# A change to a kernel

A Trainium2 kernel in raw Bass. Each change is traced through the code before it is run; then its result is given, and at the end why.

## The inputs

From the reference program:

~~~python
D_MODEL = 1024
BATCH = 1
SEQ = 256
DEPTH = 2
GRID_W = 64
CTX_LEN = 256
RMS_EPS = 1e-6
ROPE_BASE = 10000.0
FNET_GROUPS = 4
FNET_GROUP_DIM = 64
FNET_WIDTH = FNET_GROUPS * FNET_GROUP_DIM
NA_HEADS = 12
NA_HEAD_DIM = 64
NA_WIDTH = NA_HEADS * NA_HEAD_DIM
NA_KH = 8
NA_KW = 16
NA_KEYW = 2 * NA_KW
NA_NCB = GRID_W // NA_KW
AB_IN = FNET_WIDTH + 3 * NA_WIDTH
AB_OUT = FNET_WIDTH + NA_WIDTH
RET_HEADS = 4
RET_DK = D_MODEL // RET_HEADS
RET_DV = 2 * RET_DK
RET_QK = RET_HEADS * RET_DK
RET_V = RET_HEADS * RET_DV
RET_IN = 2 * RET_QK + 2 * RET_V
RET_CHUNK = 128
N_EXPERTS = 16
N_GROUPS = 4
EXPERTS_PER_GROUP = N_EXPERTS // N_GROUPS
TOP_K = 2
D_EXPERT = D_MODEL // 2
DEPTH_2 = 1
EPS = 1e-6
ATTN_GROUPS = ((128, 1), (512, 4), (2048, 16))
N_GROUPS_2 = 3
HEADS_PER_GROUP = 8
HEAD_DIM = 64
ATTN_WIDTH = HEADS_PER_GROUP * HEAD_DIM
N_ATTN_HEADS = N_GROUPS_2 * HEADS_PER_GROUP
ATTN_QKV_COLS = N_GROUPS_2 * 3 * ATTN_WIDTH
NUM_BUCKETS = 32
REL_MAX_DISTANCE = 1024
def setup_inputs(seed=0):
    out = dict(first_inputs(seed))
    for name, value in second_inputs(seed + 1).items():
        if name != "x":
            out[name + "_2"] = value
    return out
def setup_inputs(seed=0):
    import zlib
    import numpy as np
    out = dict(_drawn_inputs(seed))
    spreads = {}
    factors = {'na_rpb': 8.0,
     'norm_w_2': 3.946,
     'q_norm_w_2': 8.0,
     'k_norm_w_2': 8.0,
     'rel_bias_2': 3.478,
     'lb_fwd_2': 3.077,
     'lb_bwd_2': 3.207,
     'hg_norm_w_2': 8.0}
    for name, (base, spread) in spreads.items():
        noise = np.random.default_rng([zlib.crc32(name.encode()), seed]).standard_normal(out[name].shape)
        drawn = base * np.exp(spread * noise) if base else spread * noise
        out[name] = jnp.asarray(drawn.astype(out[name].dtype))
    for name, factor in factors.items():
        out[name] = (out[name] * factor).astype(out[name].dtype)
    return out
~~~

## The kernel

This version passes the check below. Parts that the changes do not touch are left out, as marked.

~~~python
from contextlib import ExitStack
import numpy as np
import concourse.bass as bass
# ... lines 4 to 9 stand in the diff
ACT = mybir.ActivationFunctionType
AX = mybir.AxisListType
P = 128
D = 1024
KT = D // P
SEQ = 256
T = 2 * SEQ
CTX, LAT = slice(0, SEQ), slice(SEQ, T)
SLOTS = 3
BLK = 4096
BIG = 1e30
EPS = 1e-6
GRID_W = 64
ROWS = SEQ // GRID_W
NA_H = 12
# ... lines 25 to 29 left out
EXPERTS = 16
# ... lines 31 to 35 left out
CH = 32
NCH = SEQ // CH
B_ADA = 0
B_MIX = B_ADA + 24
B_MIXO = B_MIX + 5
B_MOE0 = B_MIXO + 2
B_RET = B_MOE0 + 48
B_RETO = B_RET + 12
B_MOE1 = B_RETO + 4
# ... lines 45 to 52 left out
def columns(*parts):
    at, out = 0, {}
# ... lines 55 to 58 left out
CST, CST_N = columns(("ident", P), ("ones", P), ("ones64", P), ("flip", P), ("flip64", P), ("tri", P), ("iota", P), ("tie", 16), ("tok", 8), ("row1", 16))
CA, CA_N = columns(("dft64", 2 * P), ("cos", 2 * SEQ), ("msin", 2 * SEQ), ("keep8", GRID_W), ("shut8", GRID_W))
# ... lines 61 to 63 left out
SM, SM_N = columns(("c2", 2 * KT), ("ada_b", 96), ("norm_g", 4 * KT), ("final_g", KT), ("norm_w2", KT),
# ... lines 65 to 72 left out
def constants():
# ... lines 74 to 87 left out
    ca = np.zeros((P, CA_N), f)
    w64 = 2 * np.pi * np.outer(np.arange(64), np.arange(64)) / 64
    same = (i128[:, None] // 64 == i128[None] // 64)
    ca[:, CA["dft64"]] = np.concatenate([np.tile(np.cos(w64), (2, 2)) * same, np.tile(np.sin(w64), (2, 2)) * same], 1)
# ... lines 92 to 123 left out
    sel = np.zeros((EXPERTS, EXPERTS, P), f)
    sel[np.arange(EXPERTS), np.arange(EXPERTS)] = 1
    return dict(cst=cst, ca=ca, cb=cb, cc=cc, sel=sel.reshape(EXPERTS, EXPERTS * P))
def build(nc, w_all, h0, smalls, rpb, cst_d, ca_d, cb_d, cc_d, sel_d, toep_d, xtok_d, y_d, out_d):
    ctx = ExitStack()
    with ctx:
        def sb(name, cols):
            return ctx.enter_context(nc.sbuf_tensor(name, [P, cols], F32))
        def sem(name):
            return ctx.enter_context(nc.semaphore(name))
        ps = ctx.enter_context(nc.psum_tensor("ps", [P, 8, 512], F32))
        ring = sb("ring", SLOTS * BLK)
        hT = sb("hT", KT * T)[:, :].rearrange("p (k t) -> p k t", k=KT)
        XT = sb("XT", KT * T)[:, :].rearrange("p (k t) -> p k t", k=KT)
        cst = sb("cst", CST_N)
        sm = sb("sm", SM_N)
        c2s = sb("c2s", 2 * KT)
        modc = sb("modc", 2 * 96)[:, :].rearrange("p (l m s) -> p l m s", l=2, s=2)
        gains = sb("gains", 4 * 2 * KT)[:, :].rearrange("p (n m s) -> p n m s", n=4, s=2)
        inv_rms = sb("inv_rms", T)
# ... lines 144 to 150 stand in the diff
        ident = cst[:, CST["ident"]]
# ... lines 152 to 184 stand in the diff
        gR = area(14336, 4096).rearrange("p (m t) -> p m t", m=16)
        cb = area(18432, CB_N)
        decayT = area(21504, 2048).rearrange("p (b k t) -> p b k t", b=2, k=4)
# ... lines 188 to 216 left out
        stat2 = area(1792, 64)
        slot_tok = ctx.enter_context(nc.sbuf_tensor("slot_tok", [P, EXPERTS], I32))
# ... lines 219 to 226 stand in the diff
        c2_ready, mod_ready, tick_ready = sem("c2_ready"), sem("mod_ready"), sem("tick_ready")
        nm_sq, nm_ms, nm_std, nm_tmp, nm_x = map(sem, ("nm_sq", "nm_ms", "nm_std", "nm_tmp", "nm_x"))
        res_done = sem("res_done")
        dve_step, act_step = sem("dve_step"), sem("act_step")
        mx_mm, mx_ev = sem("mx_mm"), sem("mx_ev")
        fn_mm, fn_ev = sem("fn_mm"), sem("fn_ev")
        bias_ready = sem("bias_ready")
        na_s, na_neg, na_e, na_p, na_t, na_c, na_o, na_ev = map(sem, (
            "na_s", "na_neg", "na_e", "na_p", "na_t", "na_c", "na_o", "na_ev"))
        mo_mm, mo_ev = sem("mo_mm"), sem("mo_ev")
        rt_mm, rt_sig, gate_ready, gT_mm, gT_ev, gb_mm, gb_ev = map(sem, (
            "rt_mm", "rt_sig", "gate_ready", "gT_mm", "gT_ev", "gb_mm", "gb_ev"))
        up1, up3, silu_rdy, gated_rdy, hid_rdy, dn_mm, dn_free = map(sem, (
            "up1", "up3", "silu_rdy", "gated_rdy", "hid_rdy", "dn_mm", "dn_free"))
        xt_mm, xt_ev, x_st, sel_rdy, pos_mm, full_rdy, slots_rdy, ix_mm, ix_rdy = map(sem, (
# ... lines 242 to 248 stand in the diff
            map(sem, ("rp_mm", "rp_ev", "rope_done", "lg_ready", "dk_arg", "dk_exp", "dk_rdy", "rs_mm", "rs_rdy",
                      "ro_mm", "ro_ev", "rn_mm", "rn_std", "rn_rdy"))
        y_mm, y_ev = sem("y_mm"), sem("y_ev")
        z1_mm, z1_ev, ib_mm, ib_ev = map(sem, ("z1_mm", "z1_ev", "ib_mm", "ib_ev"))
        f_rdy, lf_rdy, b_rdy, e_rdy = map(sem, ("f_rdy", "lf_rdy", "b_rdy", "e_rdy"))
        K_rdy, K_used, pt_rdy, ho_mm, ho_ev, hn_mm, hn_std, hg_done = map(sem, (
            "K_rdy", "K_used", "pt_rdy", "ho_mm", "ho_ev", "hn_mm", "hn_std", "hg_done"))
        lb_e, lb_s, tz_mm, tz_rdy, tz_st = map(sem, ("lb_e", "lb_s", "tz_mm", "tz_rdy", "tz_st"))
        z2_mm, z2_ev, v2_mm, v2_ev = map(sem, ("z2_mm", "z2_ev", "v2_mm", "v2_ev"))
        qn_sq, qn_mm, qn_std, qn_done = map(sem, ("qn_sq", "qn_mm", "qn_std", "qn_done"))
        at_s, at_neg, at_e, at_p, at_t, at_c, at_o, at_ev = map(sem, (
            "at_s", "at_neg", "at_e", "at_p", "at_t", "at_c", "at_o", "at_ev"))
        ya_mm, ya_ev, yb_mm, yb_ev, yo_mm, yo_ev, out_done = map(sem, (
            "ya_mm", "ya_ev", "yb_mm", "yb_ev", "yo_mm", "yo_ev", "out_done"))
        def slot(n, pattern=None, **kw):
            s = ring[:, (n % SLOTS) * BLK:(n % SLOTS + 1) * BLK]
            return s.rearrange(pattern, **kw) if pattern else s
# ... lines 266 to 299 left out
        def _(pool):
            def gather(layer):
                nt = 4 if layer == 0 else 2
                pool.wait_ge(ix_rdy, layer + 1)
                pool.wait_ge(x_st, 64 if layer == 0 else 96)
                for e in range(EXPERTS):
                    if e >= 2:
                        pool.wait_ge(f_x, EXPERTS * layer + e - 1)
                    pool.indirect_dma_start(xg[:, e % 2], None, xtok_d, bass.IndirectOffsetOnAxis(
# ... lines 309 to 311 left out
                for t in range(nt):
                    for w in range(2):
# ... lines 314 to 324 stand in the diff
                    pool.dma_start(cb, cb_d).then_inc(ld_cb, 16)
            pool.dma_start(cc, cc_d).then_inc(ld_cc, 16)
# ... lines 327 to 338 left out
        def _(pe):
            def arrive(n):
                pe.wait_ge(w_full[n % SLOTS], 16 * (n // SLOTS + 1))
            def chain(out, pairs):
                for i, (a, b) in enumerate(pairs):
                    last = nc.tensor.matmul(out, a, b, start=(i == 0), stop=(i == len(pairs) - 1))
# ... lines 345 to 350 stand in the diff
                    pe.wait_ge(nm_sq, KT * i + k + 1)
                    last = nc.tensor.matmul(ps[:, 7, 0:b - a], ones, XT[:, k, a:b], start=(k == 0), stop=(k == KT - 1))
                last.then_inc(nm_ms, 1)
            def router(layer):
# ... lines 355 to 373 left out
                chain(ps[:, 5, 64:80], [(ones, chosen(j)) for j in tts]).then_inc(pos_mm, 1)
            def spread_gates(layer):
# ... lines 376 to 378 left out
                for tt in tts:
                    last = nc.tensor.matmul(ps[0:16, 1, tt * P:(tt + 1) * P], rt[:, tt * 16:tt * 16 + 16], ident,
# ... lines 381 to 387 stand in the diff
                        pe.wait_ge(gb_ev, EXPERTS * layer + e - 3)
                    nc.tensor.matmul(ps[:, 2 + e % 4, 0:n], sel[0:EXPERTS, e], gateT[0:EXPERTS, 0:n],
                                     start=True, stop=True).then_inc(gb_mm, 1)
                pe.wait_ge(gb_ev, EXPERTS * (layer + 1))
            def routed(layer):
                for s_, n in ((up1, 64), (up3, 64), (hid_rdy, 2), (dn_free, 2), (dn_mm, 128), (gT_mm, 1), (gb_mm, 16)):
# ... lines 394 to 409 stand in the diff
                        pe.wait_ge(f_xa, e + c)
                        pe.wait_ge(f_xd, e + c)
                    for k in range(KT):
                        last = nc.tensor.transpose(ps[:, k // 4, (k % 4) * P:(k % 4 + 1) * P],
                                                   xg[:, j, k * P:(k + 1) * P], ident)
                    last.then_inc(f_x, 1)
                def turn(e, j, first, last_e, half_e):
# ... lines 417 to 428 stand in the diff
                    if some:
                        pe.wait_ge(f_he, e + c)
# ... lines 431 to 443 stand in the diff
                with pe.Fori(1, EXPERTS // 2 - 1) as i:
                    for j in range(2):
# ... lines 446 to 448 left out
                for m in range(KT):
                    if m >= 2:
                        pe.wait_ge(f_cT, KT * layer + m - 1)
                    for t in range(nt):
                        if m == 0:
                            pe.wait_ge(f_cmb, 4 * layer + t + 1)
# ... lines 455 to 461 stand in the diff
            def experts(layer):
                base = B_MOE0 if layer == 0 else B_MOE1
                t0, n = (0, T) if layer == 0 else (SEQ, SEQ)
                pe.sem_inc(hid_rdy, 2)
                pe.sem_inc(dn_free, 2)
                u0, d0 = (4 * EXPERTS + 2) * layer, (8 * EXPERTS + 2) * layer
                w = [slot(base + j) for j in range(3)]
                w1, w3 = (x.rearrange("p (k m) -> p k m", k=KT) for x in w[:2])
                w2 = w[2].rearrange("p (k m) -> p k m", k=4)
                def arrive_e(e, n):
                    pe.wait_ge(w_full[n % SLOTS], e * 16 + 16 * (n // SLOTS + 1))
                with pe.Fori(0, EXPERTS) as e:
                    for m in range(4):
                        pe.wait_ge(hid_rdy, e * 4 + (u0 + m + 1))
                        for j, wj, done in ((0, w1, up1), (1, w3, up3)):
                            if m == 0:
                                arrive_e(e, base + j)
                            chain(ps[:, 2 * (m % 2) + j, 0:n],
                                  [(wj[:, k, m * P:(m + 1) * P], XT[:, k, t0:t0 + n]) for k in range(KT)]).then_inc(done, 1)
                            if m == 3:
                                release()
                    arrive_e(e, base + 2)
                    pe.wait_ge(hid_rdy, e * 4 + (u0 + 6))
                    for m in range(8):
                        pe.wait_ge(dn_free, e * 8 + (d0 + m + 1))
                        chain(ps[:, 4 + m % 2, 0:n],
# ... lines 488 to 507 stand in the diff
            unit = 0
            for b in range(5):
                arrive(B_MIX + b)
                w = slot(B_MIX + b, "p (k m) -> p k m", k=KT)
# ... lines 512 to 587 left out
            for b in range(12):
                arrive(B_RET + b)
                w = slot(B_RET + b, "p (k m) -> p k m", k=KT)
                for m in range(4):
                    if unit >= 4:
                        pe.wait_ge(rp_ev, unit - 3)
                    if 4 <= b < 8:
                        pairs = [(XT[:, k, m * P:(m + 1) * P], w[:, k]) for k in range(KT)]
                    else:
                        pairs = [(w[:, k, m * P:(m + 1) * P], XT[:, k, (0 if 2 <= b < 4 else SEQ):T]) for k in range(KT)]
# ... lines 598 to 665 left out
            def gla_scores(h):
                if h >= 2:
                    pe.wait_ge(pt_rdy, h - 1)
                for d in range(2):
                    pe.wait_ge(K_rdy, 2 * h + d + 1)
                    near, far = (0, 1) if d == 0 else (1, 0)
                    bank = 2 * (h % 2) + d
                    for c in range(NCH):
# ... lines 674 to 677 left out
                        if c // 4 == far:
                            at = SEQ + (c % 4) * CH
# ... lines 680 to 781 left out
        def _(act):
# ... lines 783 to 794 left out
            def norm_out(i):
                a, b = NORM_COLS[i]
                act.wait_ge(mod_ready, i // 2 + 1)
                for k in range(KT):
                    act.wait_ge(nm_tmp, KT * i + k + 1)
                    for seg in range(a // SEQ, 2):
                        part = XT[:, k, seg * SEQ:(seg + 1) * SEQ]
# ... lines 802 to 804 left out
            def router(layer):
                nt = 4 if layer == 0 else 2
                act.wait_ge(rt_mm, layer + 1)
                nc.scalar.activation(rt[:, 64:64 + 16 * nt], ps[:, 0, 0:16 * nt], ACT.Sigmoid).then_inc(rt_sig, 1)
                for tt in range(nt):
                    act.wait_ge(xt_mm, 4 * layer + tt + 1)
                    nc.scalar.activation(xtok[:, tt], ps[:, 1 + 2 * (tt % 2):3 + 2 * (tt % 2), :].rearrange("p b c -> p (b c)"),
                                         ACT.Copy).then_inc(xt_ev, 1)
                    act.wait_ge(xt_ev, 4 * layer + tt + 1)
                    act.dma_start(xtok_d[tt * P:(tt + 1) * P], xtok[:, tt]).then_inc(x_st, 16)
            def routed(layer):
# ... lines 816 to 829 stand in the diff
                    nc.scalar.activation(ey[:, j, 0:512], ps[:, 5, :], ACT.Copy).then_inc(f_ya, 1)
# ... lines 831 to 836 stand in the diff
                with act.Fori(1, EXPERTS // 2 - 1) as i:
                    for j in range(2):
                        turn(i * 2 + j, j, False, False, i)
# ... lines 840 to 846 stand in the diff
                nc.scalar.activation(gateT[0:EXPERTS, 0:nt * P], ps[0:EXPERTS, 1, 0:nt * P], ACT.Copy).then_inc(gT_ev, 1)
                for e in range(EXPERTS):
                    act.wait_ge(gb_mm, EXPERTS * layer + e + 1)
                    nc.scalar.activation(Gt[:, e, 0:nt * P], ps[:, 2 + e % 4, 0:nt * P], ACT.Copy).then_inc(gb_ev, 1)
                experts(layer)
            def experts(layer):
                n = T if layer == 0 else SEQ
                with act.Fori(0, EXPERTS) as e:
# ... lines 855 to 869 stand in the diff
                act.wait_ge(mx_mm, u + 1)
                if u < 2:
                    dst = fnT[:, u, :]
                elif u < 14:
                    dst = qkT[:, u - 2, :]
                elif u < 18:
# ... lines 876 to 878 left out
                nc.scalar.activation(dst, ps[:, u % 4, 0:(256 if 14 <= u < 18 else 512)], ACT.Copy).then_inc(mx_ev, 1)
            for n, (seg, f) in enumerate((s, f) for s in range(2) for f in range(2)):
                act.wait_ge(fn_mm, 2 * n + 1)
                nc.scalar.activation(acs[:, 0], ps[:, 4, :].rearrange("p (t c) -> p t c", t=2), ACT.Copy).then_inc(fn_ev, 1)
# ... lines 883 to 1016 left out
        def _(dve):
            steps = [0]
            def link(ins):
                steps[0] += 1
                ins.then_inc(dve_step, 1)
                dve.wait_ge(dve_step, steps[0])
# ... lines 1023 to 1074 left out
            def routed(layer):
# ... lines 1076 to 1083 left out
                at, val, top = rt2[:, 0:n16], rt2[:, 64:64 + n16], rt2[:, 128:128 + n16]
# ... lines 1085 to 1102 left out
                link(nc.vector.tensor_tensor(tmp2, gates, tmp, ALU.subtract))
                nc.vector.tensor_reduce(gmax, te(tmp), AX.X, ALU.add)
                link(nc.vector.tensor_reduce(gmin, te(tmp2), AX.X, ALU.add))
                dve.wait_ge(ix_mm, layer + 1)
                pair = ps[:, 6, 0:32].rearrange("p (e h) -> p e h", h=2)
                link(nc.vector.tensor_copy(rt2[:, 384:416].rearrange("p (e h) -> p e h", h=2), pair))
# ... lines 1109 to 1129 stand in the diff
                with dve.Fori(1, EXPERTS // 2 - 1) as i:
                    for j in range(2):
                        turn(i * 2 + j, j, False, False, i)
# ... lines 1133 to 1135 left out
                for t in range(nt):
                    link(nc.vector.tensor_scalar(cg[:, 0, t], cg[:, 0, t], gmax[:, t:t + 1], None, ALU.mult))
                    nc.vector.scalar_tensor_tensor(cg[:, 0, t], cg[:, 1, t], gmin[:, t:t + 1], cg[:, 0, t], ALU.mult,
                                                   ALU.add).then_inc(f_cmb, 1)
                t0 = 0 if layer == 0 else SEQ
                for m in range(KT):
                    dve.wait_ge(f_c, KT * layer + m + 1)
                    for seg in range(t0 // SEQ, 2):
                        part = hT[:, m, seg * SEQ:(seg + 1) * SEQ]
                        last = nc.vector.scalar_tensor_tensor(part, ps[:, m % 2, seg * SEQ - t0:(seg + 1) * SEQ - t0],
                                                              modc[:, layer, 40 + m, seg:seg + 1], part, ALU.mult, ALU.add)
                    last.then_inc(f_cT if m < KT - 1 else res_done, 1)
                dve.sem_inc(f_cT, 1)
# ... lines 1149 to 1155 stand in the diff
                dve.sem_inc(dve_step, after - steps[0])
                steps[0] = after
            def experts(layer):
# ... lines 1159 to 1166 left out
                with dve.Fori(0, EXPERTS) as e:
                    for m in range(4):
                        dve.wait_ge(up3, e * 4 + (u0 + m + 1))
                        nc.vector.tensor_tensor(gated[:, m % 2, 0:n], ps[:, 2 * (m % 2) + 1, 0:n],
                                                Gt[:, bass.ds(e, 1), 0:n].rearrange("p e t -> p (e t)"), ALU.mult).then_inc(gated_rdy, 1)
# ... lines 1172 to 1175 left out
                    for m in range(8):
                        dve.wait_ge(dn_mm, e * 8 + (d0 + m + 1))
                        nc.vector.tensor_tensor(acc[:, m, 0:n], acc[:, m, 0:n], ps[:, 4 + m % 2, 0:n], ALU.add).then_inc(dn_free, 1)
                dve.wait_ge(dn_free, dc + 8 * EXPERTS)
                for m in range(KT):
                    for seg in range(t0 // SEQ, 2):
                        part = hT[:, m, seg * SEQ:(seg + 1) * SEQ]
                        last = nc.vector.scalar_tensor_tensor(part, acc[:, m, seg * SEQ - t0:(seg + 1) * SEQ - t0],
# ... lines 1184 to 1204 stand in the diff
                        gains[:, n], modc[:, layer, 24 * j + 8:24 * j + 16], 1.0,
                        sm[:, SM["norm_g"]][:, KT * n:KT * (n + 1)].unsqueeze(2).broadcast_to([P, KT, 2]), ALU.add, ALU.mult)
                last.then_inc(mod_ready, 1)
            dve.wait_ge(ld_cst, 16)
# ... lines 1209 to 1214 stand in the diff
                    s = ps[:, i % 3, 0:(T if seg else SEQ)]
                    dve.wait_ge(na_s, i + 1)
                    link(nc.vector.tensor_reduce(stat[:, 4 * i:4 * i + 1], s, AX.X, ALU.max))
                    nc.vector.tensor_scalar(stat[:, 4 * i + 1:4 * i + 2], stat[:, 4 * i:4 * i + 1], -0.125, None,
# ... lines 1219 to 1226 left out
            for m in range(8):
                dve.wait_ge(mo_mm, m + 1)
                for seg in range(2):
                    part = hT[:, m, seg * SEQ:(seg + 1) * SEQ]
# ... lines 1231 to 1304 left out
            for d in range(2):
                dve.wait_ge(z1_ev, 6 + 4 * (d + 1))
                for h in range(HG):
                    at = 8 * d + h
# ... lines 1309 to 1314 left out
            nc.vector.scalar_tensor_tensor(toep[0:24, 0:511], ps[0:24, 6, 0:511], 8.0, cc[0:24, CC["shut8"]],
                                           ALU.mult, ALU.add).then_inc(tz_rdy, 1)
# ... lines 1317 to 1333 left out
            def gla_keys(h):
                for d in range(2):
                    if h:
                        dve.wait_ge(K_used, 2 * (h - 1) + d + 1)
                    K = zf[:, d]
                    diag = bass.AP(tensor=arena, offset=d * 2048, ap=[[30400, P], [SEQ + CH, NCH], [1, CH]])
                    link(nc.vector.tensor_copy(diag, bc[:, d, h].rearrange("p (c t) -> p c t", t=CH)))
                    for c in range(1, NCH):
                        if d == 0:
                            to, of = K[:, c, 0:CH * c], K[:, c - 1, 0:CH * c]
                            dec = decs[:, d, h, c - 1:c]
                        else:
                            to, of = K[:, NCH - 1 - c, CH * (NCH - c):SEQ], K[:, NCH - c, CH * (NCH - c):SEQ]
# ... lines 1347 to 1381 left out
            for i in range(len(AT_UNITS) + 2):
# ... lines 1383 to 1395 left out
                if i >= 2:
# ... lines 1397 to 1399 left out
                    part = z2[half(h), h // 2, q * P:(q + 1) * P]
# ... lines 1401 to 1418 left out
def kernel(**inputs):
# ... lines 1420 to 1423 left out
    for layer in range(2):
# ... lines 1425 to 1427 left out
    def expert_blocks(layer):
        w1 = a["moe_w1"][layer].reshape(EXPERTS, KT, P, 512).transpose(0, 2, 1, 3).reshape(EXPERTS, P, BLK)
        w3 = a["moe_w3"][layer].reshape(EXPERTS, KT, P, 512).transpose(0, 2, 1, 3).reshape(EXPERTS, P, BLK)
        w2 = a["moe_w2"][layer].reshape(EXPERTS, 4, P, D).transpose(0, 2, 1, 3).reshape(EXPERTS, P, BLK)
# ... lines 1432 to 1439 left out
    w2 = weight_blocks(a["w_in_2"][0], D, 512)
# ... lines 1441 to 1448 left out
    c2 = np.stack([columns_of(a["c_ctx"]), columns_of(a["c"][0])], -1).reshape(P, 2 * KT)
# ... lines 1450 to 1471 left out
~~~

## The check

Each version is built for the chip and then run in the instruction-level simulator with its race detector on. The run must end, and the outputs must be finite and agree with the reference within bounds. A version can fail by a data race, a semaphore race, a deadlock, NaN or inf, wrong values, a read of memory that it has not written, or a refusal by the build. The simulator fills memory that was never written with NaN and refuses most reads of bytes that still belong to an earlier tile.

## Change 1, to the kernel above

~~~diff
--- before.py
+++ after.py
@@ -4,6 +4,7 @@
 from concourse import mybir
 F32 = mybir.dt.float32
 BF16 = mybir.dt.bfloat16
+F32R = mybir.dt.float32r
 I32 = mybir.dt.int32
 U32 = mybir.dt.uint32
 ALU = mybir.AluOpType
@@ -144,7 +145,15 @@
         tiny = sb("tiny", 64)
         eps_col = tiny[:, 32:33]
         tick = ctx.enter_context(nc.sbuf_tensor("tick", [P, 32], mybir.dt.bfloat16))
-        arena = sb("arena", 30400)
+        with nc.sbuf_tensor("arena", [P, 30400], F32) as arena:
+            pass
+        lower = ctx.enter_context(nc.sbuf_tensor("lower", [P, 16064], F32))
+        w_hi, w_lo = (ctx.enter_context(nc.sbuf_tensor(n, [P, 2 * 2048], F32R))[:, :].rearrange("p (b c) -> p b c", b=2)
+                      for n in ("w_hi", "w_lo"))
+        x_hi, x_lo = (ctx.enter_context(nc.sbuf_tensor(n, [P, 2 * D], F32R))[:, :].rearrange("p (b k s) -> p b k s", b=2, k=KT)
+                      for n in ("x_hi", "x_lo"))
+        h_hi, h_lo = (ctx.enter_context(nc.sbuf_tensor(n, [P, 2 * 512], F32R))[:, :].rearrange("p (b k s) -> p b k s", b=2, k=4)
+                      for n in ("h_hi", "h_lo"))
         def area(at, cols):
             assert at + cols <= 30400
             return arena[:, at:at + cols]
@@ -152,33 +161,34 @@
         ones = cst[:, CST["ones"]]
         ones64 = cst[:, CST["ones64"]]
         flip, flip64 = cst[:, CST["flip"]], cst[:, CST["flip64"]]
+        def as_f32(rounded):
+            return rounded.bitcast(F32)
+        mod_rows = area(0, 12288)
         fnT = area(0, 1024).rearrange("p (f t) -> p f t", f=2)
         qkT = area(1024, 6144).rearrange("p (m t) -> p m t", m=12)
-        Vt = area(7168, 3072).rearrange("p (t c) -> p t c", t=4)
-        bias_na = area(10240, 6144).rearrange("p (q h k) -> p q h k", q=2, h=NA_H)
-        ca = area(16384, CA_N)
-        acs = area(18560, 1024).rearrange("p (b t c) -> p b t c", b=2, t=2)
-        probs0 = area(20000, 1024).rearrange("p (b k) -> p b k", b=2)
-        probsT0 = area(21024, 1024).rearrange("p (b k q) -> p b k q", b=2, k=4)
-        stat = area(22048, 8 * 48 + 8)
+        bias_na = area(7168, 6144).rearrange("p (q h k) -> p q h k", q=2, h=NA_H)
+        Vt = area(16384, 3072).rearrange("p (t c) -> p t c", t=4)
+        ca = area(19456, CA_N)
+        acs = area(21632, 1024).rearrange("p (b t c) -> p b t c", b=2, t=2)
+        probs0 = area(22656, 1024).rearrange("p (b k) -> p b k", b=2)
+        probsT0 = area(23680, 1024).rearrange("p (b k q) -> p b k q", b=2, k=4)
+        stat = area(24704, 8 * 48 + 8)
         acc = area(0, 4096).rearrange("p (k t) -> p k t", k=KT)
         Gt = area(4096, 8192).rearrange("p (e t) -> p e t", e=EXPERTS)
         silu_b = area(12288, 1024).rearrange("p (b t) -> p b t", b=2)
         gated = area(13312, 1024).rearrange("p (b t) -> p b t", b=2)
-        hid = area(14336, 2048).rearrange("p (m t) -> p m t", m=4)
-        sel = area(21504, 2048).rearrange("p (e m) -> p e m", e=EXPERTS)
-        rt = area(18432, 1024)
-        gateT = area(19456, 512)
+        hid = area(16384, 2048).rearrange("p (m t) -> p m t", m=4)
+        sel = area(18432, 2048).rearrange("p (e m) -> p e m", e=EXPERTS)
+        gateT = area(20480, 512)
         xtok = area(0, 4096).rearrange("p (t c) -> p t c", t=4)
         slots = area(4096, 4096).bitcast(BF16).rearrange("p (t e s) -> p t e s", t=4, e=EXPERTS)
         xg = area(8192, 2048).rearrange("p (b c) -> p b c", b=2)
-        xeT = area(10240, 2048).rearrange("p (b k s) -> p b k s", b=2, k=KT)
-        es = area(12288, 1024).rearrange("p (b f) -> p b f", b=2)
-        eh = area(13312, 1024).rearrange("p (b f) -> p b f", b=2)
-        ehT = area(14336, 1024).rearrange("p (b k s) -> p b k s", b=2, k=4)
-        ey = area(15360, 2048).rearrange("p (b c) -> p b c", b=2)
+        es = area(10240, 1024).rearrange("p (b f) -> p b f", b=2)
+        eh = area(11264, 1024).rearrange("p (b f) -> p b f", b=2)
+        ey = area(12288, 2048).rearrange("p (b c) -> p b c", b=2)
         cg = area(0, 8192).rearrange("p (w t c) -> p w t c", w=2, t=4)
-        rt2 = area(19968, 512)
+        rt = area(14336, 1024)
+        rt2 = area(15360, 512)
         qR = area(0, 2048).rearrange("p (h ab t) -> p h ab t", h=4, ab=2)
         kR = area(2048, 4096).rearrange("p (h ab t) -> p h ab t", h=4, ab=2)
         vR = area(6144, 8192).rearrange("p (t c) -> p t c", t=4)
@@ -219,8 +229,9 @@
         tok_row = ctx.enter_context(nc.sbuf_tensor("tok_row", [P, 8], I32))
         fullest = ctx.enter_context(nc.sbuf_tensor("fullest", [P, 1], I32))
         tok_bf = ctx.enter_context(nc.sbuf_tensor("tok_bf", [P, 8], BF16))
-        ld_cst, ld_sm, ld_h, ld_rpb, ld_ca, ld_cb, ld_cc, ld_sel = map(sem, (
-            "ld_cst", "ld_sm", "ld_h", "ld_rpb", "ld_ca", "ld_cb", "ld_cc", "ld_sel"))
+        ld_cst, ld_sm, ld_h, ld_rpb, ld_ca, ld_cb, ld_cc = map(sem, (
+            "ld_cst", "ld_sm", "ld_h", "ld_rpb", "ld_ca", "ld_cb", "ld_cc"))
+        ld_sel = [sem(f"ld_sel{i}") for i in range(2)]
         ld_bias2 = [sem(f"ld_bias2{j}") for j in range(2)]
         w_full = [sem(f"w_full{j}") for j in range(SLOTS)]
         w_free = sem("w_free")
@@ -242,7 +253,9 @@
             "xt_mm", "xt_ev", "x_st", "sel_rdy", "pos_mm", "full_rdy", "slots_rdy", "ix_mm", "ix_rdy"))
         f_x, f_xa, f_xd, f_u1, f_u3, f_s, f_h, f_ht, f_he, f_d, f_ya, f_yd, f_cmb, f_cT = map(sem, (
             "f_x", "f_xa", "f_xd", "f_u1", "f_u3", "f_s", "f_h", "f_ht", "f_he", "f_d", "f_ya", "f_yd", "f_cmb", "f_cT"))
-        f_c = sem("f_c")
+        f_c, f_hh = sem("f_c"), sem("f_hh")
+        hi_rdy, lo_rdy, split_used, mr_mm, mr_ev, mt_mm = map(sem, (
+            "hi_rdy", "lo_rdy", "split_used", "mr_mm", "mr_ev", "mt_mm"))
         xg_ld, y_st = ([[sem(f"{n}{i}{j}") for j in range(2)] for i in range(2)] for n in ("xg_ld", "y_st"))
         c_ld = [sem(f"c_ld{i}") for i in range(2)]
         rp_mm, rp_ev, rope_done, lg_ready, dk_arg, dk_exp, dk_rdy, rs_mm, rs_rdy, ro_mm, ro_ev, rn_mm, rn_std, rn_rdy = \
@@ -314,11 +327,11 @@
                         pool.indirect_dma_start(cg[:, w, t], None, y_d, bass.IndirectOffsetOnAxis(
                             ap=tok_row[:, 4 * w + t:4 * w + t + 1].bitcast(U32), axis=0)).then_inc(c_ld[layer], 16)
             def ungather(layer):
-                pool.nop()
+                pool.dma_start(sel[0:EXPERTS], sel_d).then_inc(ld_sel[layer], 16)
+            pool.wait_ge(mod_ready, 2)
             pool.dma_start(ca, ca_d).then_inc(ld_ca, 16)
             for layer in range(2):
                 pool.wait_ge(res_done, 2 * layer + 1)
-                pool.dma_start(sel[0:EXPERTS], sel_d).then_inc(ld_sel, 16)
                 by_load(pool, layer, gather, ungather)
                 pool.wait_ge(res_done, 2 * layer + 2)
                 if layer == 0:
@@ -345,6 +358,8 @@
                 return last
             def release():
                 nc.tensor.matmul(ps[0:32, 7, 0:2], tick[:, 0:32], tick[:, 0:2], start=True, stop=True).then_inc(w_free, 1)
+            def used():
+                nc.tensor.matmul(ps[0:32, 7, 0:2], tick[:, 0:32], tick[:, 0:2], start=True, stop=True).then_inc(split_used, 1)
             def norm(i):
                 a, b = NORM_COLS[i]
                 for k in range(KT):
@@ -381,7 +396,7 @@
                                             start=True, stop=True)
                 last.then_inc(gT_mm, 1)
                 pe.wait_ge(gT_ev, layer + 1)
-                pe.wait_ge(ld_sel, 16 * (layer + 1))
+                pe.wait_ge(ld_sel[layer], 16)
                 n = len(tts) * P
                 for e in range(EXPERTS):
                     if e >= 4:
@@ -394,16 +409,22 @@
                     pe.sem_inc(s_, n)
                 nt = 4 if layer == 0 else 2
                 c = EXPERTS * layer
-                base = B_MOE0 if layer == 0 else B_MOE1
                 pe.wait_ge(slots_rdy, layer + 1)
                 for e in range(EXPERTS):
                     last = chain(ps[:, 6, 2 * e:2 * e + 2],
                                  [(slots[:, t, e], tok_bf[:, 2 * t:2 * t + 2]) for t in range(nt)])
                 last.then_inc(ix_mm, 1)
-                w1, w3 = (slot(base + j, "p (k m) -> p k m", k=KT) for j in range(2))
-                w2 = slot(base + 2, "p (k m) -> p k m", k=4)
-                def arrive_e(e, n):
-                    pe.wait_ge(w_full[n % SLOTS], e * 16 + 16 * (n // SLOTS + 1))
+                q0 = 48 + 6 * c
+                def half_block(e, n, q, pairs, done):
+                    pe.wait_ge(lo_rdy, e * 6 + (q0 + 2 * n + q + 1))
+                    if q:
+                        release()
+                    for i, (xh, xl, at, to, first, final) in enumerate(pairs):
+                        for m, (a, b) in enumerate(((xh, w_hi), (xl, w_hi), (xh, w_lo))):
+                            last = nc.tensor.matmul(to, a, b[:, q, at:at + 512], start=(first and m == 0), stop=(final and m == 2))
+                        if final:
+                            last.then_inc(done, 1)
+                    used()
                 def turn_rows(e, j, half_e, first):
                     pe.wait_ge(xg_ld[layer][j], half_e * 16 + 16)
                     if not first:
@@ -417,12 +438,12 @@
                     some = not (first and j == 0)
                     pe.wait_ge(f_xa, e + (c + 1))
                     pe.wait_ge(f_xd, e + (c + 1))
-                    for n, w, bank, free, done in ((0, w1, 2, f_s, f_u1), (1, w3, 3, f_h, f_u3)):
-                        arrive_e(e, base + n)
+                    for n, bank, free, done in ((0, 2, f_s, f_u1), (1, 3, f_h, f_u3)):
                         if some:
                             pe.wait_ge(free, e + c)
-                        chain(ps[:, bank, :], [(xeT[:, j, k], w[:, k]) for k in range(KT)]).then_inc(done, 1)
-                        release()
+                        for q in range(2):
+                            half_block(e, n, q, [(x_hi[:, j, 4 * q + k], x_lo[:, j, 4 * q + k], 512 * k, ps[:, bank, :],
+                                                        q == 0 and k == 0, q == 1 and k == 3) for k in range(4)], done)
                     if not last_e:
                         turn_rows(e + 1, 1 - j, half_e + j, False)
                     pe.wait_ge(f_h, e + (c + 1))
@@ -431,13 +452,14 @@
                     for k in range(4):
                         last = nc.tensor.transpose(ps[:, 4, k * P:(k + 1) * P], eh[:, j, k * P:(k + 1) * P], ident)
                     last.then_inc(f_ht, 1)
-                    arrive_e(e, base + 2)
                     pe.wait_ge(f_he, e + (c + 1))
-                    for n, free in ((0, f_ya), (1, f_yd)):
-                        if some:
-                            pe.wait_ge(free, e + c)
-                        chain(ps[:, 5 + n, :], [(ehT[:, j, k], w2[:, k, n * 512:(n + 1) * 512]) for k in range(4)]).then_inc(f_d, 1)
-                    release()
+                    if some:
+                        pe.wait_ge(f_ya, e + c)
+                        pe.wait_ge(f_yd, e + c)
+                    for q in range(2):
+                        half_block(e, 2, q, [(h_hi[:, j, 2 * q + k], h_lo[:, j, 2 * q + k], 1024 * k + 512 * n, ps[:, 5 + n, :],
+                                                    q == 0 and k == 0, q == 1 and k == 1)
+                                                   for n in range(2) for k in range(2)], f_d)
                 turn_rows(0, 0, 0, layer == 0)
                 for j in range(2):
                     turn(j, j, True, False, 0)
@@ -455,7 +477,8 @@
                         last = nc.tensor.transpose(ps[:, m % 2, t * P:(t + 1) * P], cg[:, 0, t, m * P:(m + 1) * P], ident)
                     last.then_inc(f_c, 1)
             def dense(layer):
-                for s_, n in ((f_x, 16), (f_u1, 16), (f_u3, 16), (f_ht, 16), (f_d, 32), (ix_mm, 1), (f_c, 8)):
+                for s_, n in ((f_x, 16), (f_u1, 16), (f_u3, 16), (f_ht, 16), (f_d, 32), (ix_mm, 1), (f_c, 8),
+                              (split_used, 96)):
                     pe.sem_inc(s_, n)
                 spread_gates(layer)
                 experts(layer)
@@ -488,20 +511,33 @@
                               [(w2[:, k, m * P:(m + 1) * P], hid[:, k, 0:n]) for k in range(4)]).then_inc(dn_mm, 1)
                     release()
             pe.wait_ge(ld_sm, 16)
-            pe.wait_ge(c2_ready, 1)
-            c2v = c2s[:, :].rearrange("p (k s) -> p k s", s=2)
-            for layer in range(2):
-                with pe.Fori(0, 4) as i:
-                    for j in range(3):
-                        n = B_ADA + 12 * layer + j
-                        pe.wait_ge(w_full[n % SLOTS], i * 16 + 16 * (n // SLOTS + 1))
-                        w = slot(n, "p (k m) -> p k m", k=KT)
-                        for m in range(4):
-                            last = chain(ps[:, layer, bass.ds(i * 24 + (8 * j + 2 * m), 2)],
-                                         [(w[:, k, m * P:(m + 1) * P], c2v[:, k]) for k in range(KT)])
-                        last.then_inc(w_free, 1)
+            pe.wait_ge(c2_ready, 3)
+            pe.wait_ge(tick_ready, 1)
+            pe.sem_inc(split_used, 2)
+            pe.sem_inc(mr_ev, 3)
+            with pe.Fori(0, 8) as i:
+                for j in range(3):
+                    pe.wait_ge(mr_ev, i * 3 + (j + 1))
+                    for q in range(2):
+                        pe.wait_ge(lo_rdy, i * 6 + (2 * j + q + 1))
+                        if q:
+                            release()
+                        for k in range(4):
+                            for part in (w_hi, w_lo):
+                                last = nc.tensor.matmul(ps[:, j, :], x_hi[:, 0, 4 * q + k],
+                                                        part[:, q, 512 * k:512 * k + 512],
+                                                        start=(q == 0 and k == 0 and part is w_hi),
+                                                        stop=(q == 1 and k == 3 and part is w_lo))
+                        if q == 0:
+                            last.then_inc(split_used, 1)
+                        else:
+                            last.then_inc(mr_mm, 1)
+                            used()
             pe.wait_ge(ld_cst, 16)
-            pe.wait_ge(tick_ready, 1)
+            pe.wait_ge(mr_ev, 24 + 3)
+            for m in range(96):
+                last = nc.tensor.transpose(ps[:, 3, 4 * m:4 * m + 4], mod_rows[0:4, m * P:(m + 1) * P], ident[0:4, 0:4])
+            last.then_inc(mt_mm, 1)
             norm(0)
             pe.wait_ge(nm_x, KT)
             pe.wait_ge(mod_ready, 2)
@@ -816,14 +852,28 @@
                 for s_, n in ((silu_rdy, 64), (gT_ev, 1), (gb_ev, 16)):
                     act.sem_inc(s_, n)
                 c = EXPERTS * layer
+                q0 = 48 + 6 * c
+                base = B_MOE0 if layer == 0 else B_MOE1
                 def copy_rows(e, j):
                     act.wait_ge(f_x, e + (c + 1))
-                    nc.scalar.activation(xeT[:, j, 0:4], ps[:, 0, :].rearrange("p (k s) -> p k s", k=4), ACT.Copy).then_inc(f_xa, 1)
+                    nc.scalar.activation(x_hi[:, j], ps[:, 0:2, :].rearrange("p b (k s) -> p (b k) s", k=4), ACT.Copy).then_inc(f_xa, 1)
+                def split(e, n):
+                    b = base + n
+                    act.wait_ge(w_full[b % SLOTS], e * 16 + 16 * (b // SLOTS + 1))
+                    for q in range(2):
+                        act.wait_ge(split_used, e * 6 + (q0 + 2 * n + q + 1))
+                        nc.scalar.activation(w_hi[:, q], slot(b)[:, 2048 * q:2048 * (q + 1)], ACT.Copy).then_inc(hi_rdy, 1)
                 def turn(e, j, first, last_e, half_e):
+                    split(e, 1)
                     act.wait_ge(f_u1, e + (c + 1))
                     nc.scalar.activation(es[:, j], ps[:, 2, :], ACT.Silu).then_inc(f_s, 1)
+                    split(e, 2)
                     if not last_e:
                         copy_rows(e + 1, 1 - j)
+                    act.wait_ge(f_ht, e + (c + 1))
+                    nc.scalar.activation(h_hi[:, j], ps[:, 4, :].rearrange("p (k s) -> p k s", k=4), ACT.Copy).then_inc(f_hh, 1)
+                    if not last_e:
+                        split(e + 1, 0)
                     act.wait_ge(f_d, e * 2 + (2 * c + 1))
                     if not first:
                         act.wait_ge(y_st[layer][j], half_e * 16)
@@ -831,6 +881,7 @@
                     act.wait_ge(f_ya, e + (c + 1))
                     act.wait_ge(f_yd, e + (c + 1))
                     act.dma_start(y_d[bass.ds(e * P, P)], ey[:, j]).then_inc(y_st[layer][j], 16)
+                split(0, 0)
                 copy_rows(0, 0)
                 for j in range(2):
                     turn(j, j, True, False, 0)
@@ -840,7 +891,7 @@
                 for j in range(2):
                     turn(EXPERTS - 2 + j, j, False, j == 1, EXPERTS // 2 - 1)
             def dense(layer):
-                for s_, n in ((f_xa, 16), (f_s, 16), (f_ya, 16)):
+                for s_, n in ((f_xa, 16), (f_s, 16), (f_ya, 16), (f_hh, 16), (hi_rdy, 96)):
                     act.sem_inc(s_, n)
                 nt = 4 if layer == 0 else 2
                 act.wait_ge(gT_mm, layer + 1)
@@ -855,15 +906,35 @@
                     for m in range(4):
                         act.wait_ge(up1, e * 4 + (4 * EXPERTS * layer + m + 1))
                         nc.scalar.activation(silu_b[:, m % 2, 0:n], ps[:, 2 * (m % 2), 0:n], ACT.Silu).then_inc(silu_rdy, 1)
+            act.wait_ge(ld_sm, 16)
+            nc.scalar.activation(c2s[:, :], sm[:, SM["c2"]], ACT.Silu).then_inc(c2_ready, 1)
+            act.wait_ge(c2_ready, 1)
+            act.wait_ge(tick_ready, 1)
+            nc.scalar.activation(x_hi[:, 0, :, 0:2], c2s[:, :].rearrange("p (k s) -> p k s", s=2), ACT.Copy).then_inc(c2_ready, 1)
+            def rows_out(i, j):
+                act.wait_ge(mr_mm, i * 3 + (j + 1))
+                nc.scalar.activation(mod_rows[0:4, bass.ds(i * 1536 + 512 * j, 512)], ps[0:4, j, :], ACT.Copy).then_inc(mr_ev, 1)
+            def ada_turn(i, first):
+                for j in range(3):
+                    act.wait_ge(w_full[j], i * 16 + 16)
+                    for q in range(2):
+                        act.wait_ge(split_used, i * 6 + (2 * j + q + 1))
+                        nc.scalar.activation(w_hi[:, q], slot(j)[:, 2048 * q:2048 * (q + 1)], ACT.Copy).then_inc(hi_rdy, 1)
+                    if j:
+                        rows_out(i, j - 1)
+                    elif not first:
+                        rows_out(i - 1, 2)
+            ada_turn(0, True)
+            with act.Fori(1, 8) as i:
+                ada_turn(i, False)
+            rows_out(7, 2)
+            act.wait_ge(mt_mm, 1)
             for r in range(ROWS):
                 for kr in range(ROWS):
                     act.dma_start(bias_na[(r % 2) * GRID_W:(r % 2 + 1) * GRID_W, r // 2, :, kr * GRID_W:(kr + 1) * GRID_W],
                                   bass.AP(tensor=rpb.tensor,
                                           offset=(kr - r + NA_KH - 1) * RPB_W + NA_KW - GRID_W,
                                           ap=[[1, GRID_W], [RPB_HEAD, NA_H], [1, GRID_W]])).then_inc(ld_rpb, 16)
-            act.wait_ge(ld_sm, 16)
-            nc.scalar.activation(c2s[:, :], sm[:, SM["c2"]], ACT.Silu).then_inc(c2_ready, 1)
-            act.wait_ge(tick_ready, 1)
             norm_in(0)
             norm_out(0)
             for u in range(22):
@@ -1109,21 +1180,35 @@
                 pair = rt2[:, 384:416].rearrange("p (e h) -> p e h", h=2)
                 nc.vector.scalar_tensor_tensor(slot_tok[:, :], pair[:, :, 1], float(P), pair[:, :, 0], ALU.mult,
                                                ALU.add).then_inc(ix_rdy, 1)
+                q0 = 48 + 6 * c
+                base = B_MOE0 if layer == 0 else B_MOE1
                 def copy_rows(e, j):
-                    dve.wait_ge(f_x, e + (c + 1))
-                    nc.vector.tensor_copy(xeT[:, j, 4:8], ps[:, 1, :].rearrange("p (k s) -> p k s", k=4)).then_inc(f_xd, 1)
+                    dve.wait_ge(f_xa, e + (c + 1))
+                    nc.vector.tensor_tensor(x_lo[:, j], ps[:, 0:2, :].rearrange("p b (k s) -> p (b k) s", k=4),
+                                            as_f32(x_hi[:, j]), ALU.subtract).then_inc(f_xd, 1)
+                def split(e, n):
+                    for q in range(2):
+                        dve.wait_ge(hi_rdy, e * 6 + (q0 + 2 * n + q + 1))
+                        nc.vector.tensor_tensor(w_lo[:, q], slot(base + n)[:, 2048 * q:2048 * (q + 1)], as_f32(w_hi[:, q]),
+                                                ALU.subtract).then_inc(lo_rdy, 1)
                 def turn(e, j, first, last_e, half_e):
+                    split(e, 1)
                     dve.wait_ge(f_u3, e + (c + 1))
                     dve.wait_ge(f_s, e + (c + 1))
                     nc.vector.tensor_tensor(eh[:, j], es[:, j], ps[:, 3, :], ALU.mult).then_inc(f_h, 1)
+                    split(e, 2)
                     if not last_e:
                         copy_rows(e + 1, 1 - j)
-                    dve.wait_ge(f_ht, e + (c + 1))
-                    nc.vector.tensor_copy(ehT[:, j], ps[:, 4, :].rearrange("p (k s) -> p k s", k=4)).then_inc(f_he, 1)
+                    dve.wait_ge(f_hh, e + (c + 1))
+                    nc.vector.tensor_tensor(h_lo[:, j], ps[:, 4, :].rearrange("p (k s) -> p k s", k=4),
+                                            as_f32(h_hi[:, j]), ALU.subtract).then_inc(f_he, 1)
+                    if not last_e:
+                        split(e + 1, 0)
                     dve.wait_ge(f_d, e * 2 + (2 * c + 2))
                     if not first:
                         dve.wait_ge(y_st[layer][j], half_e * 16)
                     nc.vector.tensor_copy(ey[:, j, 512:1024], ps[:, 6, :]).then_inc(f_yd, 1)
+                split(0, 0)
                 copy_rows(0, 0)
                 for j in range(2):
                     turn(j, j, True, False, 0)
@@ -1149,7 +1234,7 @@
                 steps.append(steps[0])
             def dense(layer):
                 for s_, n in ((f_xd, 16), (f_h, 16), (f_he, 16), (f_yd, 16), (f_cT, 8), (f_cmb, 4 if layer == 0 else 2),
-                              (ix_rdy, 1), (slots_rdy, 1)):
+                              (ix_rdy, 1), (slots_rdy, 1), (lo_rdy, 96)):
                     dve.sem_inc(s_, n)
                 after, steps[0] = steps.pop(), steps.pop()
                 experts(layer)
@@ -1184,21 +1269,26 @@
                                                               modc[:, layer, 40 + m, seg:seg + 1], part, ALU.mult, ALU.add)
                 last.then_inc(res_done, 1)
             nc.vector.memset(tick[:, :], 0.0)
+            nc.vector.memset(as_f32(x_hi[:, 0]), 0.0)
             nc.vector.memset(eps_col, EPS).then_inc(tick_ready, 1)
-            dve.wait_ge(ld_ca, 16)
-            dve.wait_ge(ld_rpb, 16 * ROWS * ROWS)
-            for q in range(2):
-                b = bias_na[:, q].rearrange("p h (r c) -> p (h r) c", c=GRID_W)
-                shape = [P, NA_H * ROWS, GRID_W]
-                link(nc.vector.tensor_tensor(b, b, ca[:, CA["keep8"]].unsqueeze(1).broadcast_to(shape), ALU.mult))
-                last = nc.vector.tensor_tensor(b, b, ca[:, CA["shut8"]].unsqueeze(1).broadcast_to(shape), ALU.add)
-            last.then_inc(bias_ready, 1)
+            dve.wait_ge(c2_ready, 2)
+            nc.vector.tensor_tensor(x_hi[:, 0, :, 2:4], c2s[:, :].rearrange("p (k s) -> p k s", s=2), as_f32(x_hi[:, 0, :, 0:2]),
+                                    ALU.subtract).then_inc(c2_ready, 1)
+            with dve.Fori(0, 8) as i:
+                for j in range(3):
+                    for q in range(2):
+                        dve.wait_ge(hi_rdy, i * 6 + (2 * j + q + 1))
+                        nc.vector.tensor_tensor(w_lo[:, q], slot(j)[:, 2048 * q:2048 * (q + 1)], as_f32(w_hi[:, q]),
+                                                ALU.subtract).then_inc(lo_rdy, 1)
             dve.wait_ge(ld_sm, 16)
+            dve.wait_ge(mt_mm, 1)
+            parts = area(13312, 384).rearrange("p (m s) -> p m s", s=4)
+            link(nc.vector.tensor_copy(parts, ps[:, 3, 0:384].rearrange("p (m s) -> p m s", s=4)))
             for layer in range(2):
-                dve.wait_ge(w_free, 12 * (layer + 1))
-                link(nc.vector.tensor_tensor(
-                    modc[:, layer], ps[:, layer, 0:96].rearrange("p (m s) -> p m s", s=2),
-                    sm[:, SM["ada_b"]][:, 48 * layer:48 * (layer + 1)].unsqueeze(2).broadcast_to([P, 48, 2]), ALU.add))
+                part = parts[:, 48 * layer:48 * (layer + 1)]
+                link(nc.vector.tensor_tensor(modc[:, layer], part[:, :, 0:2], part[:, :, 2:4], ALU.add))
+                link(nc.vector.tensor_tensor(modc[:, layer], modc[:, layer],
+                                             sm[:, SM["ada_b"]][:, 48 * layer:48 * (layer + 1)].unsqueeze(2).broadcast_to([P, 48, 2]), ALU.add))
                 for j in range(2):
                     n = 2 * layer + j
                     last = nc.vector.scalar_tensor_tensor(
@@ -1209,6 +1299,14 @@
             nc.vector.tensor_copy(tok_bf[:, :], cst[:, CST["tok"]])
             dve.wait_ge(ld_h, 16)
             norm(0)
+            dve.wait_ge(ld_ca, 16)
+            dve.wait_ge(ld_rpb, 16 * ROWS * ROWS)
+            for q in range(2):
+                b = bias_na[:, q].rearrange("p h (r c) -> p (h r) c", c=GRID_W)
+                shape = [P, NA_H * ROWS, GRID_W]
+                link(nc.vector.tensor_tensor(b, b, ca[:, CA["keep8"]].unsqueeze(1).broadcast_to(shape), ALU.mult))
+                last = nc.vector.tensor_tensor(b, b, ca[:, CA["shut8"]].unsqueeze(1).broadcast_to(shape), ALU.add)
+            last.then_inc(bias_ready, 1)
             for i in range(len(NA_UNITS) + 1):
                 if i < len(NA_UNITS):
                     seg, h, q = NA_UNITS[i]
~~~

### Trace

1. The hunks in order.
- F32R is added.
- `arena` (30400 columns) is freed at once and covered by `lower` (16064), `w_hi`/`w_lo` (4096 each), `x_hi`/`x_lo` (2048 each), `h_hi`/`h_lo` (1024 each).
- Areas move: `bias_na`, `Vt`, `ca`, `acs`, `probs0`, `probsT0`, `stat`, `hid`, `sel`, `gateT`, `es`, `eh`, `ey`, `rt`, `rt2`. `mod_rows` is new.
- `ld_sel` becomes two semaphores. New: `f_hh`, `hi_rdy`, `lo_rdy`, `split_used`, `mr_mm`, `mr_ev`, `mt_mm`.
- Pool: `sel` loads only in `ungather`; `ca` loads after `mod_ready` 2.
- PE: `used()`, `half_block`, the new ada loop in banks 0-2, 96 transposes in bank 3.
- ACT: `split`, wider `copy_rows`, `h_hi` copy, ada turns, rpb DMAs moved later.
- DVE: `w_lo`, `x_lo`, `h_lo` subtractions, `parts`, the bias work after `norm(0)`.

2. Do the new tensors cover exactly the arena? 16064 + 8192 + 4096 + 2048 = 30400. Starts: `w_hi` 16064, `w_lo` 20160, `x_hi` 24256, `x_lo` 26304, `h_hi` 28352, `h_lo` 29376, ending at 30400. 16064 × 4 = 64256 bytes, a multiple of 128. Net growth is zero, given a stack-like allocator.

3. Startup. DVE memsets `x_hi[:, 0]` before the memset carrying `tick_ready`. ACT raises `c2_ready` to 1, waits for it and `tick_ready`, writes columns 0:2 and raises it to 2. DVE waits 2, writes 2:4, raises it to 3, and PE waits 3. All 1024 columns of `x_hi[:, 0]` are written before PE reads them. The same-dtype pairing on the matmuls is F32R with F32R; the zeros are written through an F32 view, and whether a builder objects to that is not stated by the Trainium skill. The bits are zero either way.

4. Ada semaphores, i=0: PE starts `split_used` at 2 and `mr_ev` at 3. ACT half (0,0) waits 1, half (0,1) waits 2, half (1,0) waits 3, which needs PE's first half finished. In general half h needs h+1, so h-2 is done. DVE waits `hi_rdy` h+1 and so inherits both buffers' freedom; PE waits `lo_rdy` h+1. Last h=47 waits 48, and the final `split_used` is 50.

5. Can the slot be released before ACT or DVE has read it? `release()` stands after the wait for q=1, `lo_rdy` i*6+2j+2. DVE raised that after reading the second half, and DVE had waited for ACT's read. Both readers are finished. `w_full[j]` for blocks 3i+j is i*16+16, as three slots give. 24 releases match 24 blocks.

6. Banks 0-2: block t waits `mr_ev` t+1, which is 3 plus evacuations 0..t-3. ACT turn t evacuates t-1 after splitting t. Splitting t needs PE's block t-1, which needs evacuation t-4 and that exists already. No cycle, including `rows_out(i - 1, 2)` at i=1 and the closing `rows_out(7, 2)`. Column i*1536+512*j ends at 7*1536+1024+512 = 12288.

7. Ada values. The block is k-major with 512 columns, half q holds k=4q..4q+3, and `x_hi[:, 0, 4 * q + k]` agrees. Rows 0,1 carry the high part, rows 2,3 the low part. Transposes put four values at 4m, up to column 384 of bank 3; `part[:, :, 0:2]` plus `2:4` gives the sum. The old index 24i+8j+2m is two times 12i+4j+m, the same chunk order. `start` falls only on the first product of each bank's group; the tick matmuls use bank 7, so they clear no bits of it.

8. Reuse after ada. The rpb DMAs write 7168..13312 over `mod_rows`, after ACT waits `mt_mm`; PE had waited `mr_ev` 27 first. `parts` is at 13312..13696, clear of `bias_na`. The `ca` DMA at 19456 overlaps `w_hi` and `w_lo`, but Pool waits `mod_ready` 2, later than `mt_mm` on DVE. PE also waits `mod_ready` 2 before the mixer, so bank 3 has been read. DVE waits for `ld_ca` and `ld_rpb` before the bias. PE's wait for `ca` in the Fourier part is in left-out lines.

9. DVE now runs `norm(0)` before the bias. Does something that `norm(0)` needs wait on `bias_ready`? ACT goes from the DMAs to `norm_in(0)` and `norm_out(0)` without a wait on `bias_ready`; PE goes to `norm(0)`. No cycle is visible.

10. Routed counts. q0 = 48+6c: layer 0 begins at 48, layer 1 at 144. ACT first waits `split_used` 49 against 50, middle e=7, n=1, q=0 waits 48+42+3 = 93, last (15,2,1) waits 144. PE adds one per half, six per expert, 96 in all; `dense` adds 96 to each of the three. `f_hh` is 16 on both paths.
`w_full` for base 31: blocks 31, 32, 33 sit in slots 1, 2, 0 with counts 11, 11, 12 plus e. Consistent with the ring.

11. Routed deadlock, turn e. PE gate halves need (e,0), split in the prior turn. ACT then splits (e,1); DVE follows; PE finishes `f_u3`. DVE's `eh` needs `f_s`, raised before ACT's `split(e, 2)`. PE transposes e+1's rows before waiting `f_h`, so ACT `copy_rows` proceeds, then DVE's on `f_xa`. `f_ht` leads to `f_hh`, then `f_he`. PE's down needs `lo_rdy` (e,2), `f_ya`, `f_yd` of e-1, all earlier. ACT's `split(e + 1, 0)` q=0 and q=1 need the two down halves, which need nothing later. The block (e+1,0) loads into the slot released during gate 0. At e=15 the last split is skipped. The order closes.

12. Do ACT and DVE collide in PSUM? Banks 0-1: DVE waits `f_xa`, raised by ACT's completed copy. Bank 4: DVE waits `f_hh`. PE rewrites 0-1 after `f_xa` and `f_xd`, bank 4 after `f_he`. The view `p b (k s) -> p (b k) s` has steps 512 = 4 × 128, so it merges. Each subtraction has only one PSUM input.

13. Double buffers. `x_hi[:, 1-j]` is overwritten after `f_x` for e+1, issued by PE after the gates of e and so after those of e-1. `h_hi[:, j]` follows `f_ht` of e, after the down matmuls of e-2. Down pairs: half q holds rows 2q, 2q+1 of 1024; banks 5 and 6 each start once and stop at q=1, k=1. `f_d` rises twice per expert, as waited.

14. Area overlaps in the MoE. Routed: `es` 10240, `eh` 11264, `ey` 12288..14336, `rt` to 15360, `rt2` to 15872, below 16064. Dense: `gated` ends at 14336, `hid` 16384..18432, `sel` to 20480, `gateT` to 20992. Nothing crosses. In layer 1 `rt` covers `gR`, and `w_hi` covers `gR` and `cb`; ACT has waited `rt_mm` by then, after the mixer. The `cb` load waits `res_done` 2, later than all split reads. The last readers of `cb` are left out.

15. Precision: high and low parts with three products leave only the low-low term out, which is small against fp32 bounds, assuming the F32R output rounds as designed.

16. Forecast: a pass. The riskiest access is the rewriting of `w_hi`/`w_lo` after DVE's and PE's use of them, closed by `act.wait_ge(split_used, e * 6 + (q0 + 2 * n + q + 1))`. What remains is the F32 memset of an F32R operand and the unseen `ld_ca` wait.

Verdict before the run: it passes the check (chance of passing: 76 in 100).

### Result

The version passed the check.

## Why change 1 passed

A near version failed with a data race:

~~~text
RaceCondition: Single-core race (core 0)
WRITE(inv_rms) without proper synchronization with prior op READ(inv_rms) which is DVE instruction #54, but this WRITE is only synchronized with DVE instructions through #52.
Prior Instruction I-7614 : DVE TensorTensor wait:S[dve_step]>=1 out=[dt.float32@modc_set:[[192, 128], [1, 96]]] in=[dt.float32@inv_rms_set:[[512, 128], [4, 48], [1, 2]], dt.float32@inv_rms_set+2:[[512, 128], [4, 48], [1, 2]]] op=AluOpType.add  update:S[dve_step]++1
[cut]
~~~

From that version to this one:

~~~diff
--- before.py
+++ after.py
@@ -912,5 +912,8 @@
             act.wait_ge(tick_ready, 1)
             nc.scalar.activation(x_hi[:, 0, :, 0:2], c2s[:, :].rearrange("p (k s) -> p k s", s=2), ACT.Copy).then_inc(c2_ready, 1)
-            with act.Fori(0, 8) as i:
+            def rows_out(i, j):
+                act.wait_ge(mr_mm, i * 3 + (j + 1))
+                nc.scalar.activation(mod_rows[0:4, bass.ds(i * 1536 + 512 * j, 512)], ps[0:4, j, :], ACT.Copy).then_inc(mr_ev, 1)
+            def ada_turn(i, first):
                 for j in range(3):
                     act.wait_ge(w_full[j], i * 16 + 16)
@@ -918,7 +921,12 @@
                         act.wait_ge(split_used, i * 6 + (2 * j + q + 1))
                         nc.scalar.activation(w_hi[:, q], slot(j)[:, 2048 * q:2048 * (q + 1)], ACT.Copy).then_inc(hi_rdy, 1)
-                for j in range(3):
-                    act.wait_ge(mr_mm, i * 3 + (j + 1))
-                    nc.scalar.activation(mod_rows[0:4, bass.ds(i * 1536 + 512 * j, 512)], ps[0:4, j, :], ACT.Copy).then_inc(mr_ev, 1)
+                    if j:
+                        rows_out(i, j - 1)
+                    elif not first:
+                        rows_out(i - 1, 2)
+            ada_turn(0, True)
+            with act.Fori(1, 8) as i:
+                ada_turn(i, False)
+            rows_out(7, 2)
             act.wait_ge(mt_mm, 1)
             for r in range(ROWS):
@@ -1275,5 +1283,5 @@
             dve.wait_ge(ld_sm, 16)
             dve.wait_ge(mt_mm, 1)
-            parts = inv_rms[:, 0:384].rearrange("p (m s) -> p m s", s=4)
+            parts = area(13312, 384).rearrange("p (m s) -> p m s", s=4)
             link(nc.vector.tensor_copy(parts, ps[:, 3, 0:384].rearrange("p (m s) -> p m s", s=4)))
             for layer in range(2):
~~~

The place most easily broken is the scratch for the modulation sums. DVE copies the transposed rows out of bank 3 into `parts`, and linked adds read it to form `modc`. In the near version `parts` was `inv_rms[:, 0:384]`. The message names the reader: the layer-0 `TensorTensor` into `modc_set`, waiting `dve_step` >= 1, with two `inv_rms` inputs two columns apart, which are `part[:, :, 0:2]` and `part[:, :, 2:4]`. A later write of `inv_rms` was ordered after DVE only through #52, while this read is #54.

The writer is cut from the message. Likely it is the first norm on ACT: the printed ACT code goes from the rpb DMAs to `norm_in(0)` and waits `mod_ready` only in `norm_out(0)`. The body of `norm_in` is left out.

The passing line is `parts = area(13312, 384)`. Columns 13312 to 13695 lie just past `bias_na` (7168 + 6144 = 13312) and past `mod_rows`, which ends at 12288, so the rpb DMAs do not touch them, and `inv_rms` is a separate tensor, so its writer does not either. The regrouping of `rows_out` keeps the `mr_ev` counts; no message concerns it.

The deciding rule, from the message, is that a write must be ordered after every earlier read of the same bytes by another engine. The simulator pass does not show how a chip behaves.

The trace in hindsight. The forecast was right. Step 8 decided it: "`parts` is at 13312..13696, clear of `bias_na`", though it did not ask which norm buffer the scratch must avoid, the fault the near version had. Steps 4 to 6 recount correctly: half 47 waits 48, `split_used` ends at 50, and block t waits for evacuations through t-3. Step 10 also holds: 49, 93 and 144, with slots 1, 2, 0 at 11, 11, 12. Steps 9 and 14 leaned on left-out norm and `cb` code, step 8 on the unseen `ld_ca` wait, and steps 3 and 15 on builder and rounding behaviour. In the check's terms, the pass settles the F32 memset and those waits.

To carry over. When a start-up phase borrows a buffer as scratch, check the first later writer of those bytes on every other engine and the semaphore that orders it after the last scratch read.
